# A change to a kernel

A Trainium2 kernel in Tile. Each change is traced through the code before it is run; then its result is given, and at the end why.

## The inputs

From the reference program:

~~~python
D_MODEL = 2048
BATCH = 1
SEQ = 256
DEPTH = 1
CTX_LEN = 256
GRID_W = 64
MIX_W = 2 * D_MODEL
SSD_W = MIX_W // 2
SSD_HEADS = 32
SSD_HEAD_DIM = SSD_W // SSD_HEADS
SSD_GROUPS = 8
SSD_STATE = 128
SSD_CHUNK = 128
CONV_W = 5
MLP_W = MIX_W - SSD_W
MLP_GROUPS = 16
MLP_GROUP_DIM = MLP_W // MLP_GROUPS
MLP_CHUNK = 128
GN = SSD_GROUPS * SSD_STATE
XBC_W = SSD_W + 2 * GN
DT_W = 2 * SSD_HEADS
IN_W = XBC_W + DT_W + SSD_W + 3 * MLP_W
EPS = 1e-6
kernel_name = "hybrid_ssd_chunkmlp_prefix_dit"
_drawn_inputs = setup_inputs
def setup_inputs(seed: int = 0) -> dict:
    key = jax.random.key(seed)
    ks = jax.random.split(key, 20)
    D = D_MODEL
    nrm = jax.random.normal
    x = nrm(ks[0], (BATCH, SEQ, D), jnp.float32)
    c = nrm(ks[1], (BATCH, D), jnp.float32)
    ctx = nrm(ks[2], (BATCH, CTX_LEN, D), jnp.float32)
    c_ctx = nrm(ks[3], (D,), jnp.float32)
    w_ada = nrm(ks[4], (DEPTH, D, 3 * D), jnp.float32) * (0.5 * D ** -0.5)
    b_ada = 0.01 * nrm(ks[5], (DEPTH, 3 * D), jnp.float32)
    g_pre = 1.0 + 0.05 * nrm(ks[6], (DEPTH, D), jnp.float32)
    g_post = 1.0 + 0.05 * nrm(ks[7], (DEPTH, D), jnp.float32)
    w_in = nrm(ks[8], (DEPTH, D, IN_W), jnp.float32) * D ** -0.5
    conv_w = nrm(ks[9], (DEPTH, CONV_W, XBC_W), jnp.float32) * CONV_W ** -0.5
    conv_b = 0.01 * nrm(ks[10], (DEPTH, XBC_W), jnp.float32)
    u_dt = jax.random.uniform(ks[11], (DEPTH, 2, SSD_HEADS), jnp.float32)
    dt0 = jnp.exp(u_dt * (np.log(0.1) - np.log(0.001)) + np.log(0.001))
    dt_bias = dt0 + jnp.log(-jnp.expm1(-dt0))
    a_log = jnp.log(jax.random.uniform(ks[12], (DEPTH, 2, SSD_HEADS), jnp.float32, 1.0, 16.0))
    d_skip = 1.0 + 0.1 * nrm(ks[13], (DEPTH, SSD_HEADS), jnp.float32)
    g_ssd = 1.0 + 0.05 * nrm(ks[14], (DEPTH, SSD_W), jnp.float32)
    g_v = 1.0 + 0.05 * nrm(ks[15], (DEPTH, MLP_W), jnp.float32)
    w_s = nrm(ks[16], (DEPTH, MLP_GROUPS, MLP_CHUNK, MLP_CHUNK), jnp.float32) * (0.5 * MLP_CHUNK ** -0.5)
    b_s = 1.0 + 0.05 * nrm(ks[17], (DEPTH, MLP_GROUPS, MLP_CHUNK), jnp.float32)
    g_mlp = 1.0 + 0.05 * nrm(ks[18], (DEPTH, MLP_W), jnp.float32)
    w_out = nrm(ks[19], (DEPTH, MIX_W, D), jnp.float32) * MIX_W ** -0.5
    return {"x": x, "c": c, "ctx": ctx, "c_ctx": c_ctx, "w_ada": w_ada, "b_ada": b_ada,
            "g_pre": g_pre, "g_post": g_post, "w_in": w_in, "conv_w": conv_w, "conv_b": conv_b,
            "dt_bias": dt_bias, "a_log": a_log, "d_skip": d_skip, "g_ssd": g_ssd, "g_v": g_v,
            "w_s": w_s, "b_s": b_s, "g_mlp": g_mlp, "w_out": w_out}
def setup_inputs(seed=0):
    import zlib
    import numpy as np
    out = dict(_drawn_inputs(seed))
    spreads = {}
    factors = {'ctx': 5.583,
     'c_ctx': 5.269,
     'b_ada': 4.933,
     'g_post': 3.74,
     'conv_b': 8.0,
     'd_skip': 5.914,
     'g_ssd': 5.385,
     'g_v': 8.0,
     'b_s': 6.198,
     'g_mlp': 5.461}
    for name, (base, spread) in spreads.items():
        noise = np.random.default_rng([zlib.crc32(name.encode()), seed]).standard_normal(out[name].shape)
        drawn = base * np.exp(spread * noise) if base else spread * noise
        out[name] = __import__('jax').numpy.asarray(drawn.astype(out[name].dtype))
    for name, factor in factors.items():
        out[name] = (out[name] * factor).astype(out[name].dtype)
    return out
~~~

## The kernel

This version passes the check below. Parts that the changes do not touch are left out, as marked.

~~~python
from contextlib import ExitStack
import concourse.bass as bass
import concourse.tile as tile
from concourse import mybir
from concourse.masks import make_identity
from concourse._compat import with_exitstack
F32 = mybir.dt.float32
F32R = mybir.dt.float32r
BF16 = mybir.dt.bfloat16
AF = mybir.ActivationFunctionType
ALU = mybir.AluOpType
PSUM = bass.MemoryType.PSUM
P = 128
D = 2048
KT = D // P
TOK = 512
EPS = 1e-6
NGRP = 8
FIRST = (0, 1, 2, 3, 12, 13, 15)
REST = tuple(i for i in range(32) if i not in FIRST)
NST = len(FIRST)
WST = 64 + NST * P
WH = 64 + 3 * P
NSING = 4
KD = 12
XROW = ((3, 4, 5), (6, 7, 8), (9, 10), (11, 12), (13,), (14, 15))
LAST = (-1, 4, 5, 0, 1, 2, 3, 6)
WSSD = (0, 1, 2, 3, 4, 12, 5, 6, 13, 7, 8, 14, 9, 10, 15, 11)
C_BADA, C_GPRE, C_GSSD, C_GMLP, C_BS, C_CW, C_CB, NPC = 0, 48, 64, 80, 96, 112, 272, 304
def _tile_order():
    order = []
    for g in range(NGRP):
        order += [2 * g, 2 * g + 1, 16 + g, 24 + g]
    return order
@with_exitstack
def tile_hybrid_ssd_mlp(
    ctx: ExitStack,
    tc: tile.TileContext,
    xch: bass.AP,
    xtok: bass.AP,
    ccols: bass.AP,
    crow: bass.AP,
    wada: bass.AP,
    pcols: bass.AP,
# ... lines 45 to 54 left out
):
    nc = tc.nc
    ORDER = _tile_order()
    def mkpool(**kw):
        return tc.tile_pool(reuse_waits="tile", **kw)
    cpool = ctx.enter_context(mkpool(name="cpool", bufs=1))
    hpool = ctx.enter_context(mkpool(name="hpool", bufs=1))
    wp = {}
    def load_raw(src, name):
        raw = wp["raw"].tile([P, 2048], F32, tag="raw", name=name)
        nc.sync.dma_start(raw, src)
        return raw
    def split(raw, n, name):
        hi = wp["spl"].tile([P, n], F32R, tag="hi", name=f"hi_{name}")
        lo = wp["spl"].tile([P, n], F32R, tag="lo", name=f"lo_{name}")
        nc.scalar.copy(hi, raw)
        nc.vector.tensor_tensor(lo, raw, hi.bitcast(F32), op=ALU.subtract)
        return hi, lo
    ypad = ctx.enter_context(mkpool(name="ypad", bufs=1, side="right"))
    ypad.tile([P, 120], F32, name="ypad")
    ypool = ctx.enter_context(mkpool(name="ypool", bufs=1, side="right"))
    y = ypool.tile([P, 2, D], F32, tag="big16", name="y")
    st = ExitStack()
    stx = st.enter_context(mkpool(name="stx", bufs=1, side="right"))
    wp["spl"] = st.enter_context(mkpool(name="spl0", bufs=3, side="right"))
    st2 = st.enter_context(mkpool(name="st2", bufs=2, side="right"))
    st3 = st.enter_context(mkpool(name="st3", bufs=3, side="right"))
    stp = st.enter_context(mkpool(name="stp", bufs=1, side="right"))
    wp["raw"] = st.enter_context(mkpool(name="raw0", bufs=6, side="right"))
    pc = cpool.tile([P, NPC], F32, name="pc")
    nc.scalar.dma_start(pc, pcols)
    dtc = stp.tile([P, 64], F32, name="dtc")
    ident = cpool.tile([P, P], F32, name="ident")
    make_identity(nc, ident)
    ones = cpool.tile([P, P], F32, name="ones")
    nc.vector.memset(ones, 1.0)
    def tri(pool, name, sgn, strict):
        t = pool.tile([P, P], F32, name=name)
        nc.gpsimd.memset(t, 1.0)
        nc.gpsimd.affine_select(
            out=t, in_=t, pattern=[[sgn, P]], compare_op=ALU.is_gt if strict else ALU.is_ge,
            fill=0.0, base=0, channel_multiplier=-sgn,
        )
        return t
    tri_le = tri(cpool, "tri_le", 1, False)
    tri_ge = tri(cpool, "tri_ge", -1, False)
    tri_lt = tri(cpool, "tri_lt", 1, True)
    tri_gt = tri(cpool, "tri_gt", -1, True)
    dsk = cpool.tile([P, 32], F32, name="dsk")
    hab = stp.tile([P, KT, 2, 2], F32, name="hab")
    bab = stp.tile([P, KT, 2], F32, name="bab")
    nc.vector.tensor_scalar(bab[:, :, 0], pc[:, C_BADA + 16 : C_BADA + 32], 1.0, None, op0=ALU.add)
    nc.vector.tensor_copy(bab[:, :, 1], pc[:, C_BADA : C_BADA + 16])
    gate = cpool.tile([P, 48], F32, name="gate")
    nc.gpsimd.memset(gate, 0.0)
    cpool.tile([P, 64], F32, name="cpad")
    hhi = [hpool.tile([P, TOK], F32R, name=f"hhi{k}") for k in range(KT)]
    hlo = [hpool.tile([P, TOK], F32R, name=f"hlo{k}") for k in range(KT)]
    def mm3(ps, whi, wlo, k, start, stop, lat_only=False):
        s = slice(256, 512) if lat_only else slice(0, 512)
        nc.tensor.matmul(ps, lhsT=whi, rhs=hhi[k][:, s], start=start, stop=False)
        nc.tensor.matmul(ps, lhsT=whi, rhs=hlo[k][:, s], start=False, stop=False)
        nc.tensor.matmul(ps, lhsT=wlo, rhs=hhi[k][:, s], start=False, stop=stop)
    def bc(ap, axis, n):
        u = ap.unsqueeze(axis)
        shp = list(u.shape)
        shp[axis] = n
        return u.to_broadcast(shp)
    def yseg(j):
        return y[:, j // 4, (j % 4) * 512 : (j % 4 + 1) * 512]
    zq = (yseg(2), yseg(3), yseg(7)[:, 0:256])
    zdt = yseg(1)
    slot = (1, 2, 0, 3)
    zt, e = yseg(5)[:, 0:256], yseg(5)[:, 256:512]
    s1, pl = yseg(6)[:, 0:256], yseg(6)[:, 256:512]
    s2 = yseg(4)[:, 0:256]
    at = y[:, 0, 256:512].rearrange("p (t h) -> p t h", t=4)
    fold = yseg(7)[:, 256:320]
    A = yseg(7)[:, 320:384]
    nc.vector.tensor_reduce(fold, ident.rearrange("p (g m) -> p m g", g=2), axis=mybir.AxisListType.X, op=ALU.add)
    acp = ctx.enter_context(mkpool(name="acp", bufs=2, space=PSUM))
    sps = ctx.enter_context(mkpool(name="sps", bufs=6, space=PSUM))
    def spt(shape, name):
        return sps.tile(shape, F32, tag="s", name=name)
    xT = stx.tile([P, KT, TOK], F32, name="xT")
    epsc = stp.tile([P, 1], F32, name="epsc")
    nc.vector.memset(epsc, EPS)
    sc = stp.tile([P, KT, 32], F32, name="sc")
    nc.vector.memset(sc, 0.0)
    sc2 = stp.tile([P, KT, 2], F32, name="sc2")
    nc.sync.dma_start(sc2, ccols)
    crw = wp["raw"].tile([P, 2048], F32, tag="raw", name="crw")[0:1, 0:1024].rearrange("o (v k) -> o v k", v=2)
    nc.sync.dma_start(crw, crow[:, KD * P :].unsqueeze(0))
    cb, cbj = (yseg(2), yseg(3)), yseg(0)
    part = {}
    sel = stp.tile([P, 4, 32], F32, name="sel")
    nc.vector.tensor_reduce(sel[:, 0], ident.rearrange("p (g m) -> p m g", g=4), axis=mybir.AxisListType.X, op=ALU.add)
    nc.vector.tensor_copy(sel[:, 1:4], bc(sel[:, 0], 1, 3))
    ada_raw = {}
    UNITS = [(kt,) for kt in range(NSING)] + [(m, m + 1) for m in range(NSING, KT, 2)]
    def ada_place(ci):
        if ci < 2 * NSING:
            return ci // 2, 64, 8 * (ci % 2), 8
        return (ci - 2 * NSING) // 4 + NSING, 128, 4 * (ci % 4 - 1), 4
    def ada_load(*cs):
        for ci in cs:
            ada_raw[ci] = load_raw(wada[ci], f"ada_{ci}")
    ada_ps = {}
    def ada_rows(c):
        u, k0 = c // 2, 8 * (c % 2)
        if k0 == 0:
            ada_ps[u] = spt([P, 512], f"psada{u}")
        ps = ada_ps[u]
        raw = ada_raw.pop(c)
        for kk in range(8):
            g = kk % 4
            nc.tensor.matmul(ps[32 * g : 32 * g + 32, 0:256], lhsT=sc[:, k0 + kk, :], rhs=raw[:, kk * 256 : (kk + 1) * 256],
                             start=k0 == 0 and kk < 4, stop=k0 > 0 and kk >= 4)
    def ada_keep(u):
        cp = st2.tile([P, 256], F32, tag="cp", name=f"adac{u}")
        nc.vector.tensor_copy(cp, ada_ps[u][:, 0:256])
        ada_ps[u] = cp, ada_ps[u][:, 256:260]
    def ada_sum(u):
        cp, pt = ada_ps[u]
        for q in range(2):
            nc.tensor.matmul(pt[:, 2 * q : 2 * q + 2], lhsT=cp[:, q * P : (q + 1) * P], rhs=sel[:, 0, 0:2],
                             start=True, stop=True)
    def ada_one(u):
        pt = ada_ps.pop(u)[1]
        for q in range(2):
            nc.scalar.activation(hab[:, u, q, :], pt[:, 2 * q : 2 * q + 2], AF.Identity, bias=bab[:, u, q : q + 1])
    def ada_mm(ci):
        u, n, k0, nk = ada_place(ci)
        if k0 == 0:
            ada_ps[u] = spt([P, 512], f"psada{u}")
        ps = ada_ps[u]
        raw = ada_raw.pop(ci)
        for kk in range(nk):
            k = k0 + kk
            for g in range(4):
                o = (kk * 4 + g) * n
                nc.tensor.matmul(ps[32 * g : 32 * g + 32, 0:n], lhsT=sc[:, k, :], rhs=raw[:, o : o + n],
                                 start=k == 0, stop=k == (KT if u < NSING else KD) - 1)
    def ada_part(u, i):
        q, v = divmod(i, 2)
        if i == 0:
            part[u] = ada_raw.pop(4 * u - 2 * NSING), st2.tile([P, 4, 2], F32, tag="part", name=f"part{u}")
        raw, acc = part[u]
        nc.vector.scalar_tensor_tensor(cbj, raw[:, q * 512 : (q + 1) * 512], 1.0, cb[v], op0=ALU.mult, op1=ALU.mult,
                                       accum_out=acc[:, q, v : v + 1])
    def ada_bias(u):
        acc = part[u][1]
        m = UNITS[u][0]
        nc.vector.tensor_tensor(acc, acc, bc(bab[:, m : m + 2].rearrange("p k q -> p (k q)"), 2, 2), op=ALU.add)
    def ada_fin(u):
        ps = ada_ps.pop(u)
        n = 64 * len(UNITS[u])
        tr = st2.tile([P, 128], F32, tag="row", name=f"adat{u}")
        nc.vector.transpose(tr[:, 0:n], ps[:, 0:n])
        m = UNITS[u][0]
        b = part.pop(u)[1] if u in part else bc(bab[:, m], 2, 2)
        nc.vector.tensor_tensor(hab[:, m : m + n // 64].rearrange("p k q v -> p (k q) v"),
                                tr[:, 0:n].rearrange("p (q r) -> p q r", r=32)[:, :, 0:2], b, op=ALU.add)
    ET = mybir.EngineType
# ... lines 219 to 221 left out
    def wst_load(kt):
        w = st3.tile([P, WST], F32, tag="wst", name=f"wst{kt}")
        nc.sync.dma_start(w, wst[kt])
        wraw[kt] = w
    for t in range(4):
        nc.sync.dma_start(xT[:, 4 * t : 4 * t + 4, :].rearrange("p k t -> p (k t)"), xch[t])
    ada_load(0)
    def ada_load2(c):
        ada_raw[c] = raw = wp["raw"].tile([P, 2048], F32, tag="raw", name=f"ada_{c}")
        for hf in range(2):
            nc.sync.dma_start(raw[:, hf * 1024 : (hf + 1) * 1024], wada[c][:, hf * 1024 : (hf + 1) * 1024])
    ada_load2(1)
    wraw[0] = st3.tile([P, WST], F32, tag="wst", name="wst0")
    for a, b in ((0, WH), (WH, WST)):
        nc.sync.dma_start(wraw[0][:, a:b], wst[0][:, a:b])
    ada_load(2)
    ada_load2(3)
    wst_load(1)
    ada_load(4, 5)
    nc.scalar.activation(sc[:, :, 0:2], sc2, AF.Silu)
    nc.scalar.activation(crw, crw, AF.Silu)
    nc.scalar.activation(sc2[:, 0, 0:1], epsc, AF.Sqrt)
    psw = spt([P, 512], "psw")
    def warm(*ns):
        for n in ns:
            nc.tensor.matmul(psw[:, 0:n], lhsT=ones, rhs=ones[:, 0:1].to_broadcast([P, n]), start=True, stop=True)
    warm(512, 512, 512)
    for v in range(2):
        pcv = acp.tile([P, 512], F32, tag="acc", name=f"pscb{v}")
        nc.tensor.matmul(pcv, lhsT=ones[0:1, :], rhs=crw[:, v], start=True, stop=True)
        nc.scalar.copy(cb[v], pcv)
    pss = spt([P, TOK], "pss")
    for k in range(KT):
        sq = yseg((1, 6, 0, 4, 5)[k % 5])
        if k % 2:
            nc.vector.tensor_tensor(sq, xT[:, k, :], xT[:, k, :], op=ALU.mult)
        else:
            nc.scalar.activation(sq, xT[:, k, :], AF.Square)
        g = k % 4
        nc.tensor.matmul(pss[32 * g : 32 * g + 32, :], lhsT=ones[:, 0:32], rhs=sq, start=k < 4, stop=k >= KT - 4)
        if g == 3:
            warm(512)
            if k < 12:
                warm(256)
    rb, ss4 = yseg(4), yseg(5)
    nc.vector.transpose(ss4, pss)
    psb = spt([P, KT], "psb")
    nc.tensor.matmul(psb, lhsT=sel.rearrange("p g m -> p (g m)"), rhs=ss4.rearrange("p (b i) -> p b i", i=32)[:, :, 0],
                     start=True, stop=True)
    rc = stp.tile([P, KT], F32, name="rc")
    nc.scalar.activation(rc, psb, AF.Sqrt, bias=epsc, scale=1.0 / D)
    nc.vector.reciprocal(rc, rc)
    nc.vector.tensor_copy(ss4.rearrange("p (b i) -> p b i", i=32), bc(rc, 2, 32))
    nc.vector.transpose(rb, ss4)
    ada_mm(0)
    ada_mm(1)
    warm(512, 512)
    psdt = spt([P, TOK], "psdt")
    psx = []
    for i in range(6):
        psx.append(spt([P, 512], f"psx{i}") if i < 4 else acp.tile([P, 512], F32, tag="acc", name=f"psx{i}"))
    psx.append(psx[3][:, 256:512])
    psx[3] = psx[3][:, 0:256]
    sp0 = {}
    def split_hi(kt, a=0, b=WST):
        if a == 0:
            sp0[kt] = (wp["spl"].tile([P, WST + 64], F32R, tag="hi", name=f"hi_st{kt}"),
                       wp["spl"].tile([P, WST - 64], F32R, tag="lo", name=f"lo_st{kt}"))
        nc.scalar.copy(sp0[kt][0][:, 64 + a : 64 + b], wraw[kt][:, a:b])
    def split_dt(kt):
        hi = sp0[kt][0]
        nc.vector.tensor_tensor(hi[:, 0:64], wraw[kt][:, 0:64], hi[:, 64:P].bitcast(F32), op=ALU.subtract)
    def split_lo(kt, a=64, b=WST):
        hi, lo = sp0[kt]
        nc.vector.tensor_tensor(lo[:, a - 64 : b - 64], wraw[kt][:, a:b], hi[:, 64 + a : 64 + b].bitcast(F32), op=ALU.subtract)
    def scale_x(kt):
        nc.vector.scalar_tensor_tensor(xT[:, kt, :], xT[:, kt, :], pc[:, C_GPRE + kt : C_GPRE + kt + 1], rb,
                                       op0=ALU.mult, op1=ALU.mult)
    def make_h(kt):
        sl = (slice(256, 512), slice(0, 256))
        for t in (hhi[kt], xT[:, kt, :]):
            for v, s in enumerate(sl):
                nc.scalar.activation(t[:, s], xT[:, kt, s], AF.Identity, bias=hab[:, kt, 1, v : v + 1],
                                     scale=hab[:, kt, 0, v : v + 1])
    def make_hl(kt):
        nc.vector.tensor_tensor(hlo[kt], xT[:, kt, :], hhi[kt].bitcast(F32), op=ALU.subtract)
    def dt_tok():
        nc.scalar.copy(zdt, psdt)
        ps = spt([P, 4, 64], "pstok")
        for t in range(4):
            nc.tensor.matmul(ps[:, slot[t], :], lhsT=zdt[:, t * P : (t + 1) * P], rhs=fold, start=True, stop=True)
        nc.vector.tensor_tensor(zt.rearrange("p (t h) -> p t h", t=4), ps, bc(dtc, 1, 4), op=ALU.add)
    def row_steps(kt):
        m = [("m", i) for i in range(-1, NST)]
        if kt == KT - 1:
            out_ = [("m", i) for i in LAST]
            out_.insert(3, ("t", 0))
            for i in range(2):
                out_.insert(out_.index(("m", 4 + i)) + 1, ("z", i))
            return out_
        n = kt + 1
        c_, d_, l_, h_, e_ = [(w, n) for w in ("c", "d", "l", "h", "e")]
        m0 = [("m", -1), ("p", 0), ("p", 1), ("p", 2), ("w", 0), ("q", 0), ("q", 1), ("q", 2)]
        m1 = [("m", i) for i in range(3, NST)]
        u = (n - NSING) // 2 + NSING
        x = [("x", k) for k in XROW[kt]] if kt < len(XROW) else []
        p = 4 * u - 2 * NSING
        if n < NSING:
            r = [("r", 2 * n), ("r", 2 * n + 1)]
            q = 8 if n == 1 else 6
            v = [("v", (NSING, i)) for i in range(4)] if n == NSING - 1 else []
            return (m0[:q] + r + [c_, ("k", n), d_, ("l1", n)] + m1[:1] + [("g", n), ("o", n), h_, ("l2", n)] + x[:1]
                    + [e_] + x[1:] + v + m0[q:] + m1[1:])
        if kt % 2 == 0:
            v = [("v", (u + 1, i)) for i in range(4)] if n + 1 < KT else []
            return [e_, c_, d_, l_] + v + x + m0 + m1
        v = [("v", (u, i)) for i in range(4, 8)] + [("b", u)]
        a = [("a", c) for c in range(p + 1, p + 4)]
        t = v + [("f", u), h_, d_, l_, e_] + x + [("h", n + 1)]
        if n == NSING:
            return m0[:5] + a[:2] + m0[5:] + m1[:1] + a[2:] + [c_] + t + m1[1:]
        return a[:1] + m0 + a[1:] + [c_] + t + m1
    STEPS = {"a": ada_mm, "f": ada_fin, "v": lambda ui: ada_part(*ui), "b": ada_bias, "r": ada_rows, "x": scale_x, "e": make_hl, "k": ada_keep, "g": ada_sum, "o": ada_one,
             "h": make_h, "c": split_hi, "d": split_dt, "l": split_lo,
             "l1": lambda n: split_lo(n, 64, WH), "l2": lambda n: split_lo(n, WH)}
    def dt_mm(kt, low):
        nc.tensor.matmul(psdt, lhsT=sp0[kt][0][:, 0:P], rhs=(hhi, hlo)[low][kt], start=kt == 0 and not low,
                         stop=kt == KT - 1 and bool(low))
    def step(kt, what, i):
        if what in STEPS:
            STEPS[what](i)
# ... lines 353 to 385 left out
    for kt in range(KT):
        cs = (2 * kt + 6, 2 * kt + 7) if kt + 3 < KT else ()
        if kt < NSING - 2:
            wst_load(kt + 2)
        ada_load(*cs)
        if NSING - 2 <= kt < KT - 2:
            wst_load(kt + 2)
        if kt == 5:
            nc.sync.dma_start(dtc, dtp[0:1].partition_broadcast(P))
            nc.sync.dma_start(A, dtp[1:2].partition_broadcast(P))
            nc.sync.dma_start(dsk, dskip.partition_broadcast(P))
        for what, i in row_steps(kt):
            step(kt, what, i)
    st.close()
    wp["raw"] = ctx.enter_context(mkpool(name="rawp", bufs=4))
    wp["spl"] = ctx.enter_context(mkpool(name="splp", bufs=4))
    cvs = ExitStack()
    drp = ctx.enter_context(mkpool(name="drp", bufs=1, space=bass.MemoryType.DRAM))
# ... lines 404 to 412 left out
    def load_to(n):
        while pos[0] < min(n, len(stream)):
            raws[pos[0]] = load_raw(stream[pos[0]], f"w{pos[0]}")
            pos[0] += 1
    def raw_half(u):
        load_to(u // 2 + 3)
        return raws[u // 2][:, (u % 2) * 1024 : (u % 2 + 1) * 1024]
    def split_hi(u):
        raw = raw_half(u)
        hi = wp["spl"].tile([P, 1024], F32R, tag="hi", name=f"hi_w{u}")
        nc.scalar.copy(hi, raw)
        halves[u] = (hi, None)
    def split_lo(u):
        hi = halves[u][0]
        lo = wp["spl"].tile([P, 1024], F32R, tag="lo", name=f"lo_w{u}")
        nc.vector.tensor_tensor(lo, raw_half(u), hi.bitcast(F32), op=ALU.subtract)
        halves[u] = (hi, lo)
    def split_to(n):
        while pos[1] < min(n, 2 * len(stream)):
            u = pos[1]
            raw = raw_half(u)
            if u in hold:
                for q in range(2):
                    rq, t = raw[:, q * 512 : (q + 1) * 512], hold[u] + q
                    nc.scalar.copy(hhi[t], rq)
                    nc.vector.tensor_tensor(hlo[t], rq, hhi[t].bitcast(F32), op=ALU.subtract)
            else:
                halves[u] = split(raw, 1024, f"w{u}")
            pos[1] += 1
    def half(u):
        if pos[1]:
            split_to(u + 4)
        else:
            later(0.1, lambda: split_hi(u + 3))
            later(1.4, lambda: split_lo(u + 3))
        return halves.pop(u)
    queue = []
    now = [0.0]
    seq = [0]
    def later(dt, fn):
        queue.append((now[0] + dt, seq[0], fn))
        seq[0] += 1
    def pump(dt=0.0, flush=False):
        now[0] += dt
        while True:
            due = [q for q in queue if flush or q[0] <= now[0]]
            if not due:
                return
            q = min(due)
            queue.remove(q)
            q[2]()
    done = {}
    def conv_tile(i, src, d0, ds):
# ... lines 466 to 470 left out
        T = {}
        def tap0():
            if ch < 16:
                o = cv3.tile([P, n], F32, tag="xs", name=f"xbc{i}")
            else:
                o = cv2.tile([P, n], F32, tag="cs" if lat else "bs", name=f"xbc{i}")
            nc.scalar.activation(o, src, AF.Identity, bias=pc[:, C_CB + i : C_CB + i + 1], scale=cw[:, 2:3])
            T["o"] = o
# ... lines 479 to 492 left out
        def silu():
            nc.scalar.activation(T["o"], T["o"], AF.Silu)
            done[i] = T["o"]
        later(d0, tap0)
        later(d0 + 0.9, taps)
        later(d0 + ds, silu)
    dtt = cv1.tile([P, 4, 64], F32, name="dtt")
    ed = cv1.tile([P, 384], F32, name="ed")
    acol = yseg(7)[:, 384:512].rearrange("p (a h) -> p a h", a=4)
    arow = yseg(6)[0:32].rearrange("p (a q) -> p a q", a=4)
    acs = drp.tile([32, 4 * P], F32, name="acs")
    eu = ed.rearrange("p (u h) -> p u h", h=32)
    def wctx(t, d):
        return eu[:, 4 + t if d == 0 else t]
    def wlt(d):
        return eu[:, 3 - d]
    eac = ed[:, 192:320].rearrange("p (c d h) -> p c d h", c=2, d=2)
    eat = ed[:, 320:384].rearrange("p (d h) -> p d h", d=2)
    def dt_all():
# ... lines 512 to 527 left out
        nc.vector.scalar_tensor_tensor(dtt.rearrange("p t h -> p (t h)"), zt, 0.0, pl, op0=ALU.max, op1=ALU.add)
        nc.vector.scalar_tensor_tensor(at, dtt, -1.0, bc(A, 1, 4), op0=ALU.mult, op1=ALU.mult)
        split_lo(2)
    def dt_decay():
# ... lines 532 to 534 left out
        terms = [
            (tri_lt, slice(0, 3), slice(3, 8, 2)),
            (tri_gt, slice(3, 6), slice(0, 5, 2)),
            (ones, slice(1, 5, 3), slice(3, 5)),
            (tri_le, slice(6, 9, 2), slice(0, 7, 6)),
            (tri_ge, slice(7, 10, 2), slice(1, 8, 6)),
            (ones, slice(10, 12), slice(0, 8, 7)),
        ]
        for n, (m, dst, src) in enumerate(terms):
            nc.tensor.matmul(pu[:, dst, :], lhsT=m, rhs=a8[:, src, :], start=n == 0, stop=n == len(terms) - 1)
        nc.scalar.activation(ed, psd, AF.Exp)
    def dt_weights():
        d8 = dtt.rearrange("p t (d h) -> p (t d) h", d=2)
        nc.vector.tensor_tensor(eu[:, 0:3], eu[:, 0:3], d8[:, 3:8:2], op=ALU.mult)
        nc.vector.tensor_tensor(eu[:, 3:6], eu[:, 3:6], d8[:, 0:5:2], op=ALU.mult)
    def dt_rows():
        psa = spt([32, 4, P], "psa")
        for d in range(2):
            for c in range(2):
                nc.tensor.matmul(psa[:, d * 2 + c, :], lhsT=at[:, 3 * c, d * 32 : (d + 1) * 32],
                                 rhs=tri_le if d == 0 else tri_ge, start=True, stop=True)
        nc.scalar.copy(arow, psa)
    def dt_out():
        nc.gpsimd.dma_start(acs, arow.rearrange("h a q -> h (a q)"))
        row_load(0)
    def dt_cols():
        pst = spt([P, 4, 32], "pst")
        for a in range(4):
            nc.tensor.transpose(pst[:, a, :], arow[:, a, :], ident[0:32, 0:32])
        nc.scalar.mul(acol, pst, -1.0)
    rows_ = {}
    def row_load(g):
        if g >= NGRP:
            return
        R = cv1.tile([P, 4, 2, 2, P], F32, tag="R", name=f"R{g}")
        nc.gpsimd.dma_start(R.rearrange("p h d c q -> p (h d c q)"),
                            acs[4 * g : 4 * g + 4, :].rearrange("h x -> (h x)").unsqueeze(0).partition_broadcast(P))
        rows_[g] = R
    gs_ = {}
    def hp(ap):
        return ap.rearrange("p (h q) -> p h q", h=4)
    def ssd_x(g, xi):
        S = gs_.setdefault(g, {})
        if xi == 0:
            S["xk"] = cv2.tile([P, 4, 256], F32, tag="xk", name=f"xk{g}")
        xk = S["xk"]
        xt = done.pop(4 * g + xi)
        p = spt([P, 4, P], f"ptx{g}{xi}")
        for t in range(4):
            nc.tensor.transpose(p[:, t, :], xt[:, t * P : (t + 1) * P], ident)
        S["ptx", xi] = p
    def ssd_xc(g, xi):
        nc.scalar.copy(gs_[g]["xk"][:, :, xi * P : (xi + 1) * P], gs_[g]["ptx", xi])
    def ssd_w(g):
        S = gs_[g]
        xk, h4 = S["xk"], slice(4 * g, 4 * g + 4)
        xw = cv1.tile([P, 2, 2, 256], F32, tag="xw", name=f"xw{g}")
        for t in range(2):
            for d in range(2):
                nc.gpsimd.tensor_tensor(hp(xw[:, t, d, :]), hp(xk[:, t, :]), bc(wctx(t, d)[:, h4], 2, 64), op=ALU.mult)
        xl = cv1.tile([P, 2, 256], F32, tag="xl", name=f"xl{g}")
        for d in range(2):
            nc.gpsimd.tensor_tensor(hp(xl[:, d, :]), hp(xk[:, 2 + d, :]), bc(wlt(d)[:, h4], 2, 64), op=ALU.mult)
        S["xw"], S["xl"] = xw, xl
    def ssd_b(g):
        bt = done[4 * g + 2]
        bk = cv1.tile([P, 4, P], F32, tag="bk", name=f"bk{g}")
        p = spt([P, 4, P], f"ptb{g}")
        for t in range(4):
            nc.tensor.transpose(p[:, t, :], bt[:, t * P : (t + 1) * P], ident)
        S = gs_.setdefault(g, {})
        S["bk"], S["ptb"] = bk, p
    def ssd_bc(g):
        nc.scalar.copy(gs_[g]["bk"], gs_[g]["ptb"])
    def ssd_d(g, c, h2):
        R = rows_[g]
        for h in (h2, h2 + 1):
            for d in range(2):
                nc.scalar.activation(R[:, h, d, c, :], R[:, h, d, c, :], AF.Identity,
                                     bias=acol[:, 2 * d + c, 4 * g + h : 4 * g + h + 1])
    def ssd_min(g, c):
        R = rows_[g]
        if c == 0:
            gs_.setdefault(g, {})["E"] = cv1.tile([P, 2, 4, P], F32, tag="E", name=f"E{g}")
        nc.vector.tensor_tensor(gs_[g]["E"][:, c], R[:, :, 0, c, :], R[:, :, 1, c, :], op=ALU.min)
        if c == 1:
            row_load(g + 1)
    def ssd_e(g):
        E = gs_[g]["E"]
        nc.scalar.activation(E, E, AF.Exp)
    def plan_d(d0, g, step):
        if g < NGRP:
            for n in range(4):
                later(d0 + n * step, lambda n=n: ssd_d(g, n // 2, 2 * (n % 2)))
    def plan_e(d0, g):
        if g < NGRP:
            later(d0, lambda: ssd_min(g, 0))
            later(d0 + 0.7, lambda: ssd_min(g, 1))
            later(d0 + 2, lambda: ssd_e(g))
    def ssd_cb(g):
        S = gs_[g]
        bt, ct = done[4 * g + 2], done[4 * g + 3]
        pcb = spt([P, 2, P], f"pcb{g}")
        for c in range(2):
            nc.tensor.matmul(pcb[:, c, :], lhsT=bt[:, 256 + c * P : 384 + c * P], rhs=ct[:, c * P : (c + 1) * P],
                             start=True, stop=True)
        S["pcb"] = pcb
    def ssd_cbm(g):
        S = gs_[g]
        cbf = cv1.tile([P, 2, P], F32, tag="cbf", name=f"cbf{g}")
        cbb = cv1.tile([P, 2, P], F32, tag="cbb", name=f"cbb{g}")
        nc.vector.tensor_tensor(cbb, S["pcb"], bc(tri_ge, 1, 2), op=ALU.mult)
        nc.vector.tensor_tensor(cbf, S["pcb"], bc(tri_le, 1, 2), op=ALU.mult)
        S["cbf"], S["cbb"] = cbf, cbb
    def ssd_states(g):
        S = gs_[g]
        bk, xw, xl = S["bk"], S["xw"], S["xl"]
        psc = spt([P, 2, 256], f"psc{g}")
        for t in range(2):
            nc.tensor.matmul(psc, lhsT=bk[:, t, :], rhs=xw[:, t], start=t == 0, stop=t == 1)
        psl = spt([P, 2, 256], f"psl{g}")
        for d in range(2):
            nc.tensor.matmul(psl[:, d, :], lhsT=bk[:, 2 + d, :], rhs=xl[:, d, :], start=True, stop=True)
        S["psc"], S["psl"] = psc, psl
    def ssd_hc(g):
        S = gs_[g]
        S["hs"] = cv1.tile([P, 2, 2, 256], F32, tag="hs", name=f"hs{g}")
        nc.scalar.copy(S["hs"].rearrange("p c d x -> p (c d) x")[:, 0:4:3, :], S["psc"])
    def ssd_hd(g):
        hs, h4 = gs_[g]["hs"], slice(4 * g, 4 * g + 4)
        for d in range(2):
            c = 1 - d
            nc.gpsimd.tensor_tensor(hp(hs[:, c, d, :]), hp(hs[:, 1 - c, d, :]), bc(eat[:, d, h4], 2, 64), op=ALU.mult)
    def ssd_hl(g):
        S = gs_[g]
        for d in range(2):
            hd = S["hs"][:, 1 - d, d, :]
            nc.vector.tensor_tensor(hd, S["psl"][:, d, :], hd, op=ALU.add)
    def ssd_mb(g, c):
        S = gs_[g]
        M = cv1.tile([P, 4, P], F32, tag="M", name=f"M{g}{c}")
        nc.gpsimd.tensor_tensor(M, bc(S["cbb"][:, c, :], 1, 4),
                                bc(dtt[:, 3 * c, 32 + 4 * g : 36 + 4 * g], 2, P), op=ALU.mult)
        S["M"] = M
    def ssd_m(g, c):
        S = gs_[g]
        E, M = S["E"], S["M"]
        for h in range(4):
            nc.vector.scalar_tensor_tensor(M[:, h, :], S["cbf"][:, c, :], dtt[:, 3 * c, 4 * g + h : 4 * g + h + 1],
                                           M[:, h, :], op0=ALU.mult, op1=ALU.add)
        nc.vector.tensor_tensor(E[:, c], M, E[:, c], op=ALU.mult)
    def yg(g, c):
        return y[:, c, g * 256 : (g + 1) * 256]
    def ssd_sk(g):
        for c in range(2):
            nc.gpsimd.tensor_tensor(hp(yg(g, c)), hp(gs_[g]["xk"][:, 2 + c, :]), bc(dsk[:, 4 * g : 4 * g + 4], 2, 64),
                                    op=ALU.mult)
    def ssd_o(g):
        S = gs_[g]
        ct, hs = done[4 * g + 3], S["hs"]
        S["pso"] = [spt([P, 2, 256], f"pso{g}{c}") for c in range(2)]
        for c in range(2):
            nc.tensor.matmul(S["pso"][c], lhsT=ct[:, c * P : (c + 1) * P], rhs=hs[:, c], start=True, stop=True)
    def ssd_yo(g, c):
        S = gs_[g]
        h4 = slice(4 * g, 4 * g + 4)
        yo = cv1.tile([P, 2, 256], F32, tag=f"yo{c}", name=f"yo{g}{c}")
        nc.vector.tensor_tensor(yo.rearrange("p d (h q) -> p d h q", h=4),
                                S["pso"][c].rearrange("p d (h q) -> p d h q", h=4),
                                bc(eac[:, c, :, h4], 3, 64), op=ALU.mult)
        S["yo", c] = yo
    def ssd_ya(g, c):
        yo = gs_[g]["yo", c]
        for d in range(2):
            nc.gpsimd.tensor_tensor(yg(g, c), yg(g, c), yo[:, d, :], op=ALU.add)
    def ssd_yd(g):
        S = gs_[g]
        E, xk = S["E"], S["xk"]
        ps = spt([P, 2, 2, P], f"psy{g}")
        for c in range(2):
            for q in range(2):
                for hh in range(2):
                    h = 2 * q + hh
                    nc.tensor.matmul(ps[64 * hh : 64 * hh + 64, c, q, :], lhsT=xk[:, 2 + c, h * 64 : (h + 1) * 64],
                                     rhs=E[:, c, h, :], start=True, stop=True)
        S["psy"] = ps
    def ssd_yc(g):
        S = gs_[g]
        S["yc"] = cv1.tile([P, 2, 2, P], F32, tag="M", name=f"yc{g}")
        nc.scalar.copy(S["yc"], S["psy"])
    def ssd_yt(g):
        S = gs_[g]
        S["pty"] = spt([P, 2, 2, P], f"pty{g}")
        for c in range(2):
            for q in range(2):
                nc.tensor.transpose(S["pty"][:, c, q, :], S["yc"][:, c, q, :], ident)
    def ssd_yf(g):
        ya = y[:, :, g * 256 : (g + 1) * 256]
        nc.vector.tensor_tensor(ya, ya, gs_[g]["pty"].rearrange("p c q k -> p c (q k)"), op=ALU.add)
# ... lines 734 to 761 left out
    later(9.2, dt_cols)
    later(2.5, lambda: nc.scalar.copy(zq[2], psx[6]))
    plan_tile(0, psx[0], 5, ds=7.5, tx=9.5)
    plan_tile(1, psx[1], 12.5, ds=8.5, tx=12.3)
# ... lines 766 to 771 left out
    for n, i in enumerate(REST):
        lat = ORDER[i] >= 24
        ps = acp.tile([P, 256 if lat else 512], F32, tag="acc", name=f"psx{i}")
# ... lines 775 to 788 left out
    ssq = cpool.tile([P, 3, 2, 4], F32, name="ssq")
    rr = cpool.tile([P, 3, 2], F32, name="rr")
    def rms(i):
        nc.vector.tensor_reduce(rr[:, i, :], ssq[:, i], axis=mybir.AxisListType.X, op=ALU.add)
        nc.vector.tensor_scalar(rr[:, i, :], rr[:, i, :], 1.0 / D, EPS, op0=ALU.mult, op1=ALU.add)
        nc.scalar.activation(rr[:, i, :], rr[:, i, :], AF.Sqrt)
        nc.vector.reciprocal(rr[:, i, :], rr[:, i, :])
    lt = ExitStack()
    gs = ExitStack()
    L_ = {}
    def open_lat():
        cvs.close()
        L_["big"] = ctx.enter_context(mkpool(name="big", bufs=2, side="right"))
        L_["lt2"] = lt.enter_context(mkpool(name="lt2", bufs=2))
        gsp = gs.enter_context(mkpool(name="gsp", bufs=1))
        L_["vt"] = L_["big"].tile([P, 2, D], F32, tag="b16", name="vt")
        L_["cb2"] = gsp.tile([P, D], F32, name="cb2")
        L_["junk2"] = gsp.tile([P, D], BF16, name="junk2")
        nc.gpsimd.dma_start(L_["cb2"], crow[0:1].partition_broadcast(P))
        nc.scalar.activation(L_["cb2"], L_["cb2"], AF.Silu)
    def gate_tile(j):
        raw = load_raw(wada[2 * KT + j], f"gate{j}")
        nc.vector.scalar_tensor_tensor(L_["junk2"], raw, 1.0, L_["cb2"], op0=ALU.mult, op1=ALU.mult,
                                       accum_out=gate[:, j : j + 1])
    def gate_bcast():
        gs.close()
        gp = ctx.enter_context(mkpool(name="gp", bufs=1, side="right"))
        G = gp.tile([P, D], F32, name="G")
        L_["G"] = G
        nc.gpsimd.dma_start(G, gpost.partition_broadcast(P))
        nc.vector.tensor_tensor(gate[:, 0:16], gate[:, 0:16], pc[:, C_BADA + 32 : C_BADA + 48], op=ALU.add)
        nc.vector.tensor_copy(gate[:, 32:48], gate[:, 0:16])
        gh = gp.tile([48, P], F32R, name="gh")
        gl = gp.tile([48, P], F32R, name="gl")
        g1 = gp.tile([48, P], F32R, name="g1")
        gd = gp.tile([48, 4, P], F32R, name="gd")
        gk = gp.tile([48, KT], F32, name="gk")
        nc.scalar.copy(g1, ones[0:48])
        nc.vector.tensor_tensor(gk, ident[0:48, 0:16], ident[0:48, 32:48], op=ALU.add)
        def rows():
            ps = spt([48, P], "psgt")
            nc.tensor.matmul(ps, lhsT=gate, rhs=ident, start=True, stop=True)
            nc.scalar.copy(gh, ps)
            nc.vector.tensor_tensor(gl, ps, gh.bitcast(F32), op=ALU.subtract)
            nc.vector.tensor_copy(gh[32:48], gl[32:48].bitcast(F32))
        def expand(j):
            nc.vector.tensor_tensor(gd, bc(gh.bitcast(F32), 1, 4), bc(gk[:, 4 * j : 4 * j + 4], 2, P), op=ALU.mult)
        def spread(j):
            p = spt([P, 512], f"pg{j}")
            nc.tensor.matmul(p, lhsT=g1, rhs=gd, start=True, stop=True)
            gb = G[:, j * 512 : (j + 1) * 512]
            nc.vector.tensor_tensor(gb, p, gb, op=ALU.mult)
            if j < 3:
                expand(j + 1)
# ... lines 843 to 846 left out
    def trans_split(src, j4, pair, gcol, dst_hi, dst_lo, nm):
        p = spt([P, 2, 256], f"pt{nm}{j4}{pair}")
        for jj in range(2):
            j = j4 * 4 + pair * 2 + jj
            for tk in range(2):
                nc.tensor.transpose(p[:, jj, tk * P : (tk + 1) * P], src[:, tk, j * P : (j + 1) * P], ident)
        for jj in range(2):
            j = j4 * 4 + pair * 2 + jj
            gc = pc[:, gcol + j : gcol + j + 1]
            nc.scalar.mul(dst_hi(j), p[:, jj, :], gc)
            nc.vector.scalar_tensor_tensor(dst_lo(j), p[:, jj, :], gc, dst_hi(j).bitcast(F32),
                                           op0=ALU.mult, op1=ALU.subtract)
    def lat_v(j4, pa):
        cols = slice(j4 * 512, (j4 + 1) * 512)
        for tk in range(2):
            nc.scalar.copy(L_["vt"][:, tk, cols], pa[tk])
            sqj = L_["lt2"].tile([P, 512], BF16, tag="sqj", name=f"sqv{j4}{tk}")
            nc.scalar.activation(sqj, pa[tk], AF.Square, accum_out=ssq[:, 0, tk, j4 : j4 + 1])
        if j4 == 3:
            rms(0)
    def lat_vn(j4):
        cols = slice(j4 * 512, (j4 + 1) * 512)
        gvb = L_["lt2"].tile([P, 512], F32, tag="gvb", name=f"gvb{j4}")
        nc.gpsimd.dma_start(gvb, gv[:, cols].partition_broadcast(P))
        ws = L_["lt2"].tile([P, 4, P], F32, tag="ws", name=f"ws{j4}")
        nc.gpsimd.dma_start(ws, wsp[:, 4 * j4 : 4 * j4 + 4, :])
        for tk in range(2):
            vb = L_["vt"][:, tk, cols]
            nc.vector.scalar_tensor_tensor(vb, vb, rr[:, 0, tk : tk + 1], gvb, op0=ALU.mult, op1=ALU.mult)
        L_["ws"] = ws
    def lat_sg(j4):
        ws = L_["ws"]
        L_["sg"] = []
        for tk in range(2):
            p = spt([P, 512], f"psg{j4}{tk}")
            for gi in range(4):
                g = 4 * j4 + gi
                nc.tensor.matmul(p[:, gi * P : (gi + 1) * P], lhsT=ws[:, gi, :],
                                 rhs=L_["vt"][:, tk, g * P : (g + 1) * P], start=True, stop=True)
            L_["sg"].append(p)
    def lat_u(j4, pa):
        for tk in range(2):
            ub = L_["lt2"].tile([P, 512], F32, tag="uz", name=f"ub{j4}{tk}")
            nc.scalar.copy(ub, pa[tk])
            p = L_["sg"][tk]
            for gi in range(4):
                g = 4 * j4 + gi
                s = slice(gi * P, (gi + 1) * P)
                nc.vector.scalar_tensor_tensor(L_["vt"][:, tk, g * P : (g + 1) * P], p[:, s],
                                               pc[:, C_BS + g : C_BS + g + 1], ub[:, s], op0=ALU.add, op1=ALU.mult)
    def lat_z(kind, j4, pa):
        src = L_["vt"] if kind == 2 else y
        cols = slice(j4 * 512, (j4 + 1) * 512)
        if kind == 3 and j4 == 0:
            L_["yah"] = L_["big"].tile([P, KT, 256], F32R, tag="b16", name="yah")
            L_["yal"] = L_["big"].tile([P, KT, 256], F32R, tag="b16", name="yal")
        for tk in range(2):
            sz = L_["lt2"].tile([P, 512], F32, tag="uz", name=f"sz{kind}{j4}{tk}")
            nc.scalar.activation(sz, pa[tk], AF.Silu)
            tb = src[:, tk, cols]
            nc.vector.tensor_tensor(tb, tb, sz, op=ALU.mult)
            sqj = L_["lt2"].tile([P, 512], BF16, tag="sqj", name=f"sq{kind}{j4}{tk}")
# ... lines 909 to 911 left out
    def lat_t(kind, j4, pair):
        if kind == 2:
            trans_split(L_["vt"], j4, pair, C_GMLP, lambda j: hhi[j][:, 0:256], lambda j: hlo[j][:, 0:256], "m")
        else:
            yah, yal = L_["yah"], L_["yal"]
            trans_split(y, j4, pair, C_GSSD, lambda j: yah[:, j, :], lambda j: yal[:, j, :], "a")
    base = 2 * len(REST)
    for blk in range(16):
        kind, j4 = divmod(blk, 4)
        if blk == 0:
            pa = [acp.tile([P, 512], F32, tag="acc", name="pa00"), spt([P, 512], "pa01")]
        elif blk % 2 == 0:
            pa = [acp.tile([P, 512], F32, tag="acc", name=f"pa{blk}{tk}") for tk in range(2)]
# ... lines 925 to 929 left out
        for u in range(8):
# ... lines 931 to 940 left out
            if blk == 0 and u == 7:
                pump(flush=True)
                man.close()
                pos[1] = max(halves) + 1
# ... lines 945 to 957 left out
    base += 128
    pump(flush=True)
    lt.close()
    op1 = ctx.enter_context(mkpool(name="op1", bufs=1))
    op2 = ctx.enter_context(mkpool(name="op2", bufs=2))
    G, yah, yal = L_["G"], L_["yah"], L_["yal"]
    ob = ypool.tile([P, 2, D], F32, tag="big16", name="ob")
    oss = op1.tile([P, 2, 5], F32, name="oss")
    ro = op1.tile([P, 2], F32, name="ro")
    def oproj(hf, banks, order):
        live = {}
# ... lines 969 to 981 left out
    def ofinish(tk, b, c0=0, n=512, own=None):
        t = slice(tk * P, (tk + 1) * P)
        p = bk1[tk * 4 + b][:, c0 : c0 + n] if own is None else own
        for j in range(12, 16):
            wh, wl = (h[4 * (j - 12) + b][:, c0 : c0 + n] for h in (hhi, hlo))
            nc.tensor.matmul(p, lhsT=yah[:, j, t], rhs=wh, start=own is not None and j == 12, stop=False)
            nc.tensor.matmul(p, lhsT=yah[:, j, t], rhs=wl, start=False, stop=False)
            nc.tensor.matmul(p, lhsT=yal[:, j, t], rhs=wh, start=False, stop=j == 15)
    plain = [(j, tk, b) for j in range(16) for b2 in (0, 2) for tk in range(2) for b in (b2, b2 + 1)]
    bk0 = [acp.tile([P, 512], F32, tag="acc", name=f"pm{i}") if i < 2 else spt([P, 512], f"pm{i}") for i in range(8)]
# ... lines 992 to 995 left out
    bk1 = [acp.tile([P, 512], F32, tag="acc", name=f"pq{i}") if i < 2 else spt([P, 512], f"pq{i}") for i in range(8)]
# ... lines 997 to 1000 left out
    epso = op1.tile([P, 2], F32, name="epso")
# ... lines 1002 to 1004 left out
    def o_add(p, tk, c0, n):
        o = ob[:, tk, c0 : c0 + n]
        nc.vector.scalar_tensor_tensor(o, p, rr[:, 2, tk : tk + 1], o, op0=ALU.mult, op1=ALU.add)
    def o_sq(tk, i, c0, n):
        sqj = op2.tile([P, 512], BF16, tag="sqo", name=f"sqo{tk}{i}")
        nc.scalar.activation(sqj[:, 0:n], ob[:, tk, c0 : c0 + n], AF.Square, accum_out=oss[:, tk, i : i + 1])
    def o_gate(tk, c0, n):
        b, q = divmod(c0, 512)
        if q == 0:
            ogs[tk, b] = op2.tile([P, 512], F32, tag="og", bufs=5, name=f"og{tk}{b}")
        nc.vector.tensor_tensor(ogs[tk, b][:, q : q + n], ob[:, tk, c0 : c0 + n], L_["G"][:, c0 : c0 + n], op=ALU.mult)
    def o_sum(tk, b):
        o_add(bk1[tk * 4 + b], tk, 512 * b, 512)
        o_sq(tk, b, 512 * b, 512)
        o_gate(tk, 512 * b, 512)
    def o_rec(tk):
        nc.vector.reciprocal(ro[:, tk : tk + 1], ro[:, tk : tk + 1])
    def o_out(tk, b, q):
        cs = slice(b * 512, (b + 1) * 512)
        xb = xf[tk][:, cs]
        nc.vector.scalar_tensor_tensor(xb, ogs[tk, b], ro[:, tk : tk + 1], xb, op0=ALU.mult, op1=ALU.add)
        q.dma_start(out[tk * P : (tk + 1) * P, cs], xb)
# ... lines 1027 to 1030 left out
    pr = acp.tile([P, 512], F32, tag="acc", name="pr")[:, 0:256]
# ... lines 1032 to 1038 left out
    for b in range(3):
        o_out(0, b, nc.scalar if b % 2 else nc.sync)
        if b == 0:
            o_sum(1, 0)
# ... lines 1043 to 1045 left out
    px = spt([P, 512], "px")
    nc.tensor.matmul(px, lhsT=ident, rhs=xf[1][:, 1024:1536], start=True, stop=False)
    o_add(bk1[7], 1, 1536, 512)
    o_sq(1, 3, 1536, 256)
# ... lines 1050 to 1058 left out
    dg = op1.tile([P, P], F32, name="dg")
    nc.scalar.mul(dg, ident, ro[:, 1:2])
    nc.tensor.matmul(px, lhsT=dg, rhs=ogs[1, 2], start=False, stop=True)
    for b in (0, 1, 3):
        o_out(1, b, nc.sync)
    xb = xf[1][:, 1024:1536]
    nc.scalar.copy(xb, px)
    nc.scalar.dma_start(out[P : 2 * P, 1024:1536], xb)
    man.close()
_INS = ["xch", "xtok", "ccols", "crow", "wada", "pcols", "dtp", "dskip", "gpost", "gv", "wst", "wxbc", "wlat", "wsp", "wout"]
_OUTS = [((256, 2048), "float32")]
def _layout(i):
    import numpy as np
    i = {k: np.asarray(v) for k, v in i.items()}
    x, c, cx = i["x"][0], i["c"][0], i["ctx"][0]
    w_in, w_out, w_ada = i["w_in"][0], i["w_out"][0], i["w_ada"][0]
    order = _tile_order()
    a = {}
    xc = np.concatenate([cx, x], axis=0)
    a["xch"] = xc.T.reshape(4, 4, P, TOK).transpose(0, 2, 1, 3).reshape(4, P, D)
    a["xtok"] = x.reshape(2, P, D)
    a["ccols"] = np.stack([c.reshape(KT, P).T, i["c_ctx"].reshape(KT, P).T], axis=2)
    wada = np.empty((48, P, D), w_ada.dtype)
    ss = w_ada[:, : 2 * D].reshape(KT, P, 2, KT, 4, 32)[:, :, ::-1].transpose(0, 1, 4, 3, 2, 5)
    sd = w_ada[KD * P :, : 2 * D].reshape((KT - KD) * P, 2, KT, P)[:, ::-1].transpose(0, 2, 1, 3)
    for kt in range(NSING):
        r = ss[:, :, :, kt] if kt == 0 else ss[:, :, :, kt].transpose(0, 1, 3, 2, 4)
        wada[2 * kt : 2 * kt + 2] = r.reshape(2, 8, P, 256).transpose(0, 2, 1, 3).reshape(2, P, D)
    for m in range(NSING, KT, 2):
        wada[2 * m] = sd[:, m : m + 2].transpose(3, 1, 2, 0).reshape(P, D)
        wada[2 * m + 1 : 2 * m + 4] = ss[:KD, :, :, m : m + 2].reshape(3, 4, P, 512).transpose(0, 2, 1, 3).reshape(3, P, D)
    wada[32:] = w_ada[:, 2 * D :].reshape(KT, P, 16, P).transpose(2, 3, 0, 1).reshape(16, P, D)
    a["wada"] = wada
    cw = i["conv_w"][0].reshape(5, 32, P)[:, order].transpose(2, 1, 0).reshape(P, 160)
    cb = i["conv_b"][0].reshape(32, P)[order].T
    a["pcols"] = np.concatenate(
        [i["b_ada"][0].reshape(48, P).T, i["g_pre"][0].reshape(KT, P).T, i["g_ssd"][0].reshape(KT, P).T,
         i["g_mlp"][0].reshape(KT, P).T, i["b_s"][0].T, cw, cb], axis=1)
    a["dtp"] = np.stack([i["dt_bias"][0].reshape(64), i["a_log"][0].reshape(64)])
    a["dskip"] = i["d_skip"].reshape(1, 32)
    a["gpost"] = i["g_post"].reshape(1, D)
    a["gv"] = i["g_v"].reshape(1, D)
    a["crow"] = np.stack([c.reshape(D), i["c_ctx"].reshape(D)])
    wk = w_in.reshape(KT, P, -1)
    xbc = wk[:, :, :4096].reshape(KT, P, 32, P)[:, :, order]
    a["wst"] = np.concatenate([wk[:, :, 4096:4160], xbc[:, :, list(FIRST)].reshape(KT, P, NST * P)], axis=2)
    a["wxbc"] = xbc[:, :, list(REST)].transpose(2, 1, 0, 3).reshape(len(REST), P, D)
    cols = {"z": 4160, "u": 6208, "v": 8256, "m": 10304}
    blocks = []
    for n in "vumz":
        w = wk[:, :, cols[n] : cols[n] + 2048].reshape(4, 4, P, 4, 512)
        blocks.append(w.transpose(3, 0, 2, 1, 4).reshape(16, P, 2048))
    a["wlat"] = np.concatenate(blocks, axis=0)
    a["wsp"] = i["w_s"][0].transpose(2, 0, 1)
    a["wout"] = w_out.reshape(32, P, D)
    return a
def kernel(**inputs):
    import numpy as _np
    import concourse.bacc as _bacc
    import concourse.tile as _tile
    from concourse import mybir as _mybir
# ... lines 1120 to 1123 left out
    for name in _INS:
        a = _np.ascontiguousarray(laid[name])
        arrays[f"in_{name}_dram"] = a
        args.append(nc.dram_tensor(f"in_{name}_dram", a.shape, _mybir.dt.from_np(a.dtype), kind="ExternalInput").ap())
    for n, (shape, dtype) in enumerate(_OUTS):
        dt = _mybir.dt.from_np(_np.dtype(dtype))
        args.append(nc.dram_tensor(f"out_{n}_dram", shape, dt, kind="ExternalOutput").ap())
    with _tile.TileContext(nc) as tc:
        tile_hybrid_ssd_mlp(tc, *args)
    r = _run(nc, [arrays], core_ids=[0])
    return r.results[0]["out_0_dram"].reshape(1, 256, 2048)
~~~

## The check

Each version is built for the chip and then run in the instruction-level simulator with its race detector on. The run must end, and the outputs must be finite and agree with the reference within bounds. A version can fail by a data race, a semaphore race, a deadlock, NaN or inf, wrong values, a read of memory that it has not written, or a refusal by the build. The simulator fills memory that was never written with NaN and refuses most reads of bytes that still belong to an earlier tile. Tile gives a tile its slot at its first write; tiles of one tag take their slots in the order in which the code first writes them, while other ready work may be reordered; a deadlock over slots is found when the kernel is built. The race detector takes semaphore waits and drains, with what follows from them, as order. Queue order serves between TensorE's matmuls and transposes, except in the row-tile case below; on another engine it does not order a compute instruction's write after an earlier compute instruction's read, whatever the distance. It also counts as data races, when nothing orders them, two engines on one PSUM bank and 32-partition quadrant, reads included; two matmuls from different row tiles of one tiling mode into one bank and quadrant; and two Pool instructions in which different Q7 cores both read or both write the same 16 partitions, the cores being counted from each operand's start partition. A wait on an engine's compute instruction covers its earlier compute instructions. Most reads of SBUF or PSUM bytes last written under another tensor's name are refused, padding included.

## Change 1, to the kernel above

~~~diff
--- before.py
+++ after.py
@@ -23,7 +23,7 @@
 WH = 64 + 3 * P
 NSING = 4
 KD = 12
-XROW = ((3, 4, 5), (6, 7, 8), (9, 10), (11, 12), (13,), (14, 15))
+XROW = ((3, 4, 5), (6, 7, 8), (9,), (10, 11), (12, 13), (14, 15))
 LAST = (-1, 4, 5, 0, 1, 2, 3, 6)
 WSSD = (0, 1, 2, 3, 4, 12, 5, 6, 13, 7, 8, 14, 9, 10, 15, 11)
 C_BADA, C_GPRE, C_GSSD, C_GMLP, C_BS, C_CW, C_CB, NPC = 0, 48, 64, 80, 96, 112, 272, 304
@@ -143,8 +143,7 @@
     nc.vector.memset(sc, 0.0)
     sc2 = stp.tile([P, KT, 2], F32, name="sc2")
     nc.sync.dma_start(sc2, ccols)
-    crw = wp["raw"].tile([P, 2048], F32, tag="raw", name="crw")[0:1, 0:1024].rearrange("o (v k) -> o v k", v=2)
-    nc.sync.dma_start(crw, crow[:, KD * P :].unsqueeze(0))
+    sqr = wp["raw"].tile([P, 2048], F32, tag="raw", name="sqr")
     cb, cbj = (yseg(2), yseg(3)), yseg(0)
     part = {}
     sel = stp.tile([P, 4, 32], F32, name="sel")
@@ -239,24 +238,29 @@
     wst_load(1)
     ada_load(4, 5)
     nc.scalar.activation(sc[:, :, 0:2], sc2, AF.Silu)
-    nc.scalar.activation(crw, crw, AF.Silu)
     nc.scalar.activation(sc2[:, 0, 0:1], epsc, AF.Sqrt)
     psw = spt([P, 512], "psw")
     def warm(*ns):
         for n in ns:
             nc.tensor.matmul(psw[:, 0:n], lhsT=ones, rhs=ones[:, 0:1].to_broadcast([P, n]), start=True, stop=True)
     warm(512, 512, 512)
+    pcv = [acp.tile([P, 512], F32, tag="acc", name=f"pscb{v}") for v in range(2)]
     for v in range(2):
-        pcv = acp.tile([P, 512], F32, tag="acc", name=f"pscb{v}")
-        nc.tensor.matmul(pcv, lhsT=ones[0:1, :], rhs=crw[:, v], start=True, stop=True)
-        nc.scalar.copy(cb[v], pcv)
+        dgc = yseg(4 + v)
+        nc.vector.tensor_tensor(dgc.rearrange("p (k q) -> p k q", k=KT - KD), bc(ident, 1, KT - KD),
+                                bc(sc[:, KD:, v], 2, P), op=ALU.mult)
+        nc.tensor.matmul(pcv[v], lhsT=ones, rhs=dgc, start=True, stop=True)
+    nc.scalar.copy(cb[0], pcv[0])
+    sqs = [sqr[:, q * 512 : (q + 1) * 512] for q in range(4)] + [yseg(1), yseg(6), yseg(0)]
     pss = spt([P, TOK], "pss")
     for k in range(KT):
-        sq = yseg((1, 6, 0, 4, 5)[k % 5])
+        sq = sqs[k % 7]
         if k % 2:
             nc.vector.tensor_tensor(sq, xT[:, k, :], xT[:, k, :], op=ALU.mult)
         else:
             nc.scalar.activation(sq, xT[:, k, :], AF.Square)
+            if k == 0:
+                nc.scalar.copy(cb[1], pcv[1])
         g = k % 4
         nc.tensor.matmul(pss[32 * g : 32 * g + 32, :], lhsT=ones[:, 0:32], rhs=sq, start=k < 4, stop=k >= KT - 4)
         if g == 3:
@@ -330,8 +334,8 @@
             r = [("r", 2 * n), ("r", 2 * n + 1)]
             q = 8 if n == 1 else 6
             v = [("v", (NSING, i)) for i in range(4)] if n == NSING - 1 else []
-            return (m0[:q] + r + [c_, ("k", n), d_, ("l1", n)] + m1[:1] + [("g", n), ("o", n), h_, ("l2", n)] + x[:1]
-                    + [e_] + x[1:] + v + m0[q:] + m1[1:])
+            return (m0[:q] + r + [c_, ("k", n), d_, ("l1", n)] + m1[:1] + [("g", n), ("o", n), h_, ("l2", n)] + (v[:2] or x[:1])
+                    + [e_] + v[2:] + (x if v else x[1:]) + m0[q:] + m1[1:])
         if kt % 2 == 0:
             v = [("v", (u + 1, i)) for i in range(4)] if n + 1 < KT else []
             return [e_, c_, d_, l_] + v + x + m0 + m1
@@ -804,7 +808,7 @@
         L_["vt"] = L_["big"].tile([P, 2, D], F32, tag="b16", name="vt")
         L_["cb2"] = gsp.tile([P, D], F32, name="cb2")
         L_["junk2"] = gsp.tile([P, D], BF16, name="junk2")
-        nc.gpsimd.dma_start(L_["cb2"], crow[0:1].partition_broadcast(P))
+        nc.gpsimd.dma_start(L_["cb2"], crow.partition_broadcast(P))
         nc.scalar.activation(L_["cb2"], L_["cb2"], AF.Silu)
     def gate_tile(j):
         raw = load_raw(wada[2 * KT + j], f"gate{j}")
@@ -1098,7 +1102,7 @@
     a["dskip"] = i["d_skip"].reshape(1, 32)
     a["gpost"] = i["g_post"].reshape(1, D)
     a["gv"] = i["g_v"].reshape(1, D)
-    a["crow"] = np.stack([c.reshape(D), i["c_ctx"].reshape(D)])
+    a["crow"] = c.reshape(1, D)
     wk = w_in.reshape(KT, P, -1)
     xbc = wk[:, :, :4096].reshape(KT, P, 32, P)[:, :, order]
     a["wst"] = np.concatenate([wk[:, :, 4096:4160], xbc[:, :, list(FIRST)].reshape(KT, P, NST * P)], axis=2)
~~~

### Trace

1. The diff, hunk by hunk.
   - `XROW` moves the scaling of channel tiles 10 to 13 between rows 2, 3 and 4.
   - `crw` and its DMA go. `sqr`, a [P, 2048] F32 tile of pool `raw0`, tag `raw`, appears.
   - The Silu of `crw` goes. Two diagonals `dgc` in `yseg(4)` and `yseg(5)` feed matmuls into two `acc` tiles, and `cb[0]` is copied before the square loop.
   - The square scratch rotates over seven places, four of them quarters of `sqr`. `cb[1]` is copied after the k = 0 square.
   - `row_steps` places `v` steps around `e_` when n = 3.
   - `cb2` is loaded from a one-row `crow`, and `_layout` makes `crow` one row.

2. `XROW`: is every tile scaled once and before its use? The rows give 3,4,5 / 6,7,8 / 9 / 10,11 / 12,13 / 14,15, which is 3 to 15 once each. `make_h(10)` is first issued in row 9, since an odd row kt from 3 to 13 issues `h_` and `("h", n + 1)`, so row 7 gives h(8) and h(9) and row 8 has none. Tile 10 is scaled in row 3. The order is kept.

3. The diagonals: are operands and values right? `bc(ident, 1, 4)` is [P, 4, 128], `bc(sc[:, KD:, v], 2, P)` is [P, 4, 128], and `dgc` viewed with k = 4 is [P, 4, 128]. The vector multiply has SBUF operands only. Column (k, q) holds `sc[q, 12 + k, v]` at partition q and zero elsewhere. With `lhsT=ones` the K = 128 sum puts silu(c)[(12 + k)·128 + q] on every partition. That equals the old broadcast of `crow[:, KD * P :]`, because `ccols` carries c as `c.reshape(KT, P).T`. The output is 512 fp32, one bank. `sc` is written by the Silu activation above, and `ident` by `make_identity`.

4. The `acc` banks: `bufs=2`, `pscb0` and `pscb1` take both, and both are read by scalar copies. The next `acc` tiles are `psx4` and `psx5`, whose writes wait for those copies. By its data and its `acc` banks, nothing in that path needs a later instruction.

5. `yseg(4)` and `yseg(5)`: the squares no longer use them, and `ss4` and `rb` are written there after the matmuls that read `dgc`. These are tracked accesses of one tile `y`, so the write after read receives its wait.

6. Now `sqr`, and where its slot comes from. The `tile()` call sits where `crw` was, but no DMA follows it. Its first write is in the loop at k = 0: `sqs[0]` is `sqr[:, 0:512]`, written by `nc.scalar.activation(sq, xT[:, k, :], AF.Square)`. The first writes of tag `raw` in code order before that are:
   - `ada_load(0)` writes `ada_0`.
   - `ada_load2(1)` writes `ada_1`.
   - `ada_load(2)` writes `ada_2`.
   - `ada_load2(3)` writes `ada_3`.
   - `ada_load(4, 5)` writes `ada_4` and `ada_5`.
   
   That is six tiles, and `raw0` has `bufs=6`. `sqr` is the seventh.

7. In the version before, the count was also seven, so what differs? There the order was `crw`, `ada_0` to `ada_5`. The seventh was `ada_5`, which took the slot of `crw` once the two `pscb` matmuls had read it. Those depended on the `crow` DMA, the Silu, `ones` and the `acc` banks, and on nothing later. The DMA of `ada_5` could wait harmlessly.

8. In the new version `sqr` needs one of `ada_0` to `ada_5` released. Who reads `ada_0` and `ada_1`? The only readers are `ada_mm(0)` and `ada_mm(1)`, which pop them after the square loop. `ada_2` to `ada_5` are popped by `ada_rows` steps, in rows 0 and 1 of the main loop, later still. The printed code from the loads to the loop has no other reader.

9. Could the scheduler issue `ada_mm(0)` ahead of the square loop, since its operands `sc` and `ada_0` are ready? It writes `psada0`, a tile of tag `s` in `sps`. The first writes of tag `s` in code order are `psw`, `pss`, `psb`, `psada0`. Six banks are enough, but the first writes within a tag keep code order, so `psada0` cannot be first written before `psb`.

10. `psb` is written by the matmul with `rhs=ss4...`. `ss4` comes from `nc.vector.transpose(ss4, pss)`, and that needs the complete `pss`. `pss` accumulates sixteen matmuls, each reading its `sq`. For k = 0, 1, 2, 3, and again for 7 to 10 and 14, 15, the `sq` is in `sqr`. So `psb` depends on the first write of `sqr`.

11. The chain closes. The k = 0 square waits for a `raw` slot. The earliest slot waits for the `ada_mm(0)` matmuls. Their `psada0` comes after `psb`, `psb` after `pss`, and `pss` after the k = 0 square. `pss` itself cannot begin, because its first write is the k = 0 matmul of `sqr`. Independent work such as `warm` or the `xT` loads frees no `raw` slot. Does a square in `yseg` (k = 4, 5, 6) help? It only fills another part of the sum.

12. Could `sqr` be placed ahead of `ada_5` by reordering? Within one tag the first writes stay in code order, and all six DMAs stand earlier in the text. The left-out lines 219 to 221 stand before the loads. The diff adds no write of `sqr` other than the squares. The finding does not depend on unseen lines.

13. The remaining places, briefly. For n = 3, `v` has four entries: `ada_part` of unit 4 pops `ada_raw[8]`, loaded in row 1 by `cs = (8, 9)`, while the steps run in row 2. It reads `cb[0]` and `cb[1]`, both written by then. `x` is (9,), emitted once after `v[2:]`. Row 1 has an empty `v` and keeps `x[:1]` and `x[1:]`. Row 0 does the same.

14. `crow.partition_broadcast(P)` on a (1, 2048) input has the same shape as `crow[0:1]` of the former two rows, and it still holds c. That closes with `a["crow"] = c.reshape(1, D)`.

15. Weighing: arithmetic, banks and shapes hold. The slot cycle of steps 6 to 11 does not depend on timing: six tiles fill the six `raw` slots, and the reader that would free the first stands behind `psb`. The forecast is a deadlock over slots, found while the kernel is built, before any value is computed.

Verdict before the run: it deadlocks (chance of passing: 4 in 100).

### Result

The version deadlocked.

~~~text
DeadlockException: Deadlock detected!
Tile sqr_163 (needed by I-206, InstActivation from kernel.py::261) is waiting for a slot of tag 'raw' of pool 'raw0' (bufs=6); all of that tag's slots are held by ada_0_173, ada_1_175, ada_2_181, ada_3_183, ada_4_188, ada_5_190.
Tile wst3_412 (needed by I-413, InstDMACopy from kernel.py::223) is waiting for a slot of tag 'wst' of pool 'st3' (bufs=3); all of that tag's slots are held by wst0_178, wst1_186, wst2_346.
If the tiles on a line above must be live at the same time, raise bufs= for their tag or give some of them another tag.
  line 1135, in kernel: with _tile.TileContext(nc) as tc:
~~~

## Trying a fix

Steps 6 to 11 found this fault. `sqr_163`, needed by the Square activation I-206, is seventh on tag `raw` behind `ada_0_173` to `ada_5_190`, which hold all six slots. `sqr` must be written before the sixth load; its last matmul can then free a slot.

~~~diff
--- before.py
+++ after.py
@@ -237,5 +237,5 @@
     ada_load2(3)
     wst_load(1)
-    ada_load(4, 5)
+    ada_load(4)
     nc.scalar.activation(sc[:, :, 0:2], sc2, AF.Silu)
     nc.scalar.activation(sc2[:, 0, 0:1], epsc, AF.Sqrt)
@@ -268,4 +268,5 @@
             if k < 12:
                 warm(256)
+    ada_load(5)
     rb, ss4 = yseg(4), yseg(5)
     nc.vector.transpose(ss4, pss)
~~~

`ada_0` to `ada_4` and `sqr` now fill six slots. `ada_5` is seventh and waits for the `sqr` matmuls, which need none of the later loads. `ada_rows(5)` reads it in row 1, and `ada_6` and `ada_7` follow `ada_mm(0)` and `ada_mm(1)`. No space is added. The `wst` wait should go, since rows can advance. The remaining risk is a fault in the new diagonals or row order that the build failure hid. Chance of passing: 90 in 100.

The patched version passed the check.

The run confirms that the build orders the program and that results agree with the reference; the patched version was not run on a chip. The patch cures the cycle and keeps every hunk of the change. It gives up issuing the `ada_5` load before the squares. "`sqr` must be written before the sixth load" is too strong: `bufs=7` for `raw0` would break the same cycle, if the space allows, which no run tested.

## Why change 1 failed

The deciding rule comes from the stated check: a slot is given at first write, and tiles of one tag are first written in code order. A `tile()` call takes no slot. `psada0` stands behind `psb` in tag `s` by the same rule.

What protected these lines before was that the squares were written to `yseg` places of `y` and needed no slot of tag `raw`, whose first of seven tiles was `crw`. `ada_5` waited only for the matmuls that read it, and those needed no later load.

The `wst3` line was a consequence of the same stall: it went with the patch, which touches no `wst` line.

On a chip. The build stops while the instructions are being ordered, so no program exists and nothing reaches a chip.

The trace in hindsight. The forecast was right, and by the real cause: step 6 decided it by its count, and steps 8 to 11 closed the cycle. Step 1 is false in "tiles 10 to 13": only 10 and 12 change rows, while 11 stays in row 3 and 13 in row 4. Step 12's "all six DMAs" is false: six tiles are loaded by eight, as `ada_load2` issues two each for `ada_1` and `ada_3`. The result settles step 12's question: `sqr` did not get ahead of `ada_5`. No deciding step rested on left-out lines. The pass of the patched version agrees with steps 3 to 5, 13 and 14, which found no fault in the rest of the change.

To carry over. When the first write of a tile moves later, recount the first writes of its tag up to that point against `bufs`. If the earlier tiles can hold every slot, at least one of them must be released by work that does not depend on the moved write, either directly or indirectly, as here through the order of another tag.
